# A change to a kernel

A Trainium2 kernel in Tile for eight cores. Each change is traced through the code before it is run; then its result is given, and at the end why.

## The inputs

From the reference program:

~~~python
D_MODEL = 1024
BATCH = 1
SEQ = 256
DEPTH = 1
HEAD_DIM = 64
MOBA_HEADS = D_MODEL // 128
MOBA_WIDTH = MOBA_HEADS * HEAD_DIM
DIFF_HEADS = D_MODEL // 256
DIFF_QK_WIDTH = DIFF_HEADS * 2 * HEAD_DIM
DIFF_VDIM = 2 * HEAD_DIM
DIFF_WIDTH = DIFF_HEADS * DIFF_VDIM
MIX_WIDTH = MOBA_WIDTH + DIFF_WIDTH
IN_WIDTH = 4 * MOBA_WIDTH + 2 * DIFF_QK_WIDTH + 2 * DIFF_WIDTH
MOBA_BLOCK = 256
MOBA_TOPK = 3
MOBA_QCHUNK = 32
DIFF_QBLOCK = 128
NORM_EPS = 1e-6
NEG_INF = -1e30
kernel_name = "hymba_moba_diffattn_alibi_block"
_drawn_inputs = setup_float32
def setup_float32(seed: int = 0) -> dict:
    key = jax.random.key(0)
    ks = jax.random.split(key, 13)
    f32 = jnp.float32
    nrm = lambda k, shape: jax.random.normal(k, shape, dtype=f32)
    return {
        "x": nrm(ks[0], (BATCH, SEQ, D_MODEL)),
        "norm_g": 1.0 + 0.02 * nrm(ks[1], (DEPTH, D_MODEL)),
        "w_in": nrm(ks[2], (DEPTH, D_MODEL, IN_WIDTH)) * D_MODEL ** -0.5,
        "moba_q_norm": 1.0 + 0.02 * nrm(ks[3], (DEPTH, HEAD_DIM)),
        "moba_k_norm": 1.0 + 0.02 * nrm(ks[4], (DEPTH, HEAD_DIM)),
        "diff_q_norm": 1.0 + 0.02 * nrm(ks[5], (DEPTH, HEAD_DIM)),
        "diff_k_norm": 1.0 + 0.02 * nrm(ks[6], (DEPTH, HEAD_DIM)),
        "lambda_q1": 0.1 * nrm(ks[7], (DEPTH, HEAD_DIM)),
        "lambda_k1": 0.1 * nrm(ks[8], (DEPTH, HEAD_DIM)),
        "lambda_q2": 0.1 * nrm(ks[9], (DEPTH, HEAD_DIM)),
        "lambda_k2": 0.1 * nrm(ks[10], (DEPTH, HEAD_DIM)),
        "diff_subln": 1.0 + 0.02 * nrm(ks[11], (DEPTH, DIFF_VDIM)),
        "w_out": nrm(ks[12], (DEPTH, MIX_WIDTH, D_MODEL)) * MIX_WIDTH ** -0.5,
    }
def setup_float32(seed=0):
    import zlib
    import numpy as np
    out = dict(_drawn_inputs(seed))
    spreads = {}
    factors = {'norm_g': 4.009,
     'moba_q_norm': 8.0,
     'moba_k_norm': 8.0,
     'diff_q_norm': 8.0,
     'diff_k_norm': 8.0,
     'lambda_q1': 25.992,
     'lambda_k1': 40.624,
     'lambda_q2': 21.78,
     'lambda_k2': 32.977,
     'diff_subln': 24.467}
    for name, (base, spread) in spreads.items():
        noise = np.random.default_rng([zlib.crc32(name.encode()), seed]).standard_normal(out[name].shape)
        drawn = base * np.exp(spread * noise) if base else spread * noise
        out[name] = __import__('jax').numpy.asarray(drawn.astype(out[name].dtype))
    for name, factor in factors.items():
        out[name] = (out[name] * factor).astype(out[name].dtype)
    return out
def setup_inputs():
    return {k: jnp.asarray(v).astype(jnp.bfloat16) for k, v in setup_float32(0).items()}
~~~

## The kernel

This version passes the check below.

~~~python
import numpy as np
import concourse.bass as bass
from concourse import mybir
BF = mybir.dt.bfloat16
F16 = mybir.dt.float16
F32 = mybir.dt.float32
F32R = mybir.dt.float32r
ALU = mybir.AluOpType
ACT = mybir.ActivationFunctionType
AX = mybir.AxisListType
ET = mybir.EngineType
GROUPS = [list(range(8))]
EPS = 1e-6
LAMBDA_INIT = 0.2
NEG = -1e30
WS = 16.0
def input_shard_spec():
    return {
        "w_in": (None, None, "core_a"),
        "w_out": (None, None, ("core_a", "core_b", "hbm")),
    }
def _core_table():
    rows = np.zeros((8, 128, 8), np.float32)
    for i in range(8):
        f, j = divmod(i, 4)
        if f == 0:
            s0, s1 = 2.0 ** -(2 * j + 1), 2.0 ** -(2 * j + 2)
        else:
            s0 = s1 = 2.0 ** (-2.0 * (j + 1))
        rows[i, :, 0] = f
        rows[i, :, 1] = 1 - f
        rows[i, :, 2] = s0
        rows[i, :, 3] = s1
        rows[i, :, 4] = f / 128.0
        rows[i, :, 5] = f * EPS + (1 - f)
    return rows
def kernel(tc, ins, outs):
    nc = tc.nc
    table = nc.inline_tensor(_core_table(), name="core_table")
    with (
        tc.sbuf_pool(name="sb", bufs=1) as sb,
        tc.psum_pool(name="ps", bufs=1) as ps,
        tc.manual_schedule(engines={ET.PE, ET.Activation, ET.DVE, ET.SP, ET.Pool}),
    ):
        _body(tc, nc, ins, outs, table, sb, ps)
def _body(tc, nc, ins, outs, table, sb, ps):
    x, w_in, w_out, out = ins["x"], ins["w_in"], ins["w_out"], outs[0]
    V, S, P, T = nc.vector, nc.scalar, nc.gpsimd, nc.tensor
    S.preload_act_table_set("natural_log_exp_and_others")
    x_sb = sb.tile([128, 2, 1024], BF, name="x_sb")
    for t in range(2):
        nc.sync.dma_start(out=x_sb[:, t, :], in_=x[0, t * 128:(t + 1) * 128, :])
    g8 = sb.tile([128, 8], BF, name="g8")
    nc.sync.dma_start(out=g8[:], in_=ins["norm_g"][0].rearrange("(p c) -> p c", c=8))
    lamv = sb.tile([128, 4, 64], BF, name="lamv")
    pid_a = S.partition_id()
    j_a = S.snap(pid_a % 4)
    pid_s = nc.sync.partition_id()
    j_s = nc.sync.snap(pid_s % 4)
    wv = w_in[0].rearrange("(p c) (s j e) -> p c s j e", c=8, s=4, j=4)
    wqk = sb.tile([128, 2, 8, 128], BF, name="wqk")
    wvg = sb.tile([128, 2, 8, 128], BF, name="wvg")
    def load_w(eng, j, s, dst, a=0, b=8):
        eng.dma_start(out=dst[:, a:b, :], in_=wv[:, a:b, s, bass.ds(j, 1), :].rearrange("p c o e -> p c (o e)"))
    for a in (0, 4):
        load_w(S, j_a, 1, wqk[:, 1, :, :], a, a + 4)
    for a in (0, 4):
        load_w(nc.sync, j_s, 0, wqk[:, 0, :, :], a, a + 4)
    ct = sb.tile([128, 8], F32, name="ct")
    nc.sync.dma_start(out=ct[:], in_=table[bass.ds(pid_s, 1), :, :].rearrange("o p k -> (o p) k"))
    for r, nm_ in enumerate(("lambda_q1", "lambda_k1", "lambda_q2", "lambda_k2")):
        nc.sync.dma_start(out=lamv[:, r, :], in_=ins[nm_][:, :].to_broadcast([128, 64]))
    for sl, d in ((3, 1), (2, 0)):
        for a in (0, 4):
            load_w(nc.sync, j_s, sl, wvg[:, d, :, :], a, a + 4)
    wo = sb.tile([128, 8, 128], BF, name="wo")
    for r in range(0, 8, 2):
        nc.sync.dma_start(out=wo[:, r:r + 2, :], in_=w_out[0, r * 128:(r + 2) * 128, :].rearrange("(r p) e -> p r e", p=128))
    zero = sb.tile([128, 128], BF, name="zero")
    V.memset(zero[:], 0.0)
    rows = sb.tile([128, 128], BF, name="rows")
    V.memset(rows[:], 0.0)
    zwide = sb.tile([128, 512], BF, name="zwide")
    P.memset(zwide[:], 0.0)
    blk = sb.tile([128, 128], BF, name="blk")
    V.memset(blk[:], 0.0)
    V.memset(blk[0:64, 0:64], 1.0)
    V.memset(blk[64:128, 64:128], 1.0)
    one1 = sb.tile([128, 128], BF, name="one1")
    V.memset(one1[:], 1.0)
    ones = sb.tile([128, 128], BF, name="ones")
    V.memset(ones[:], 1.0)
    pid_v = V.partition_id()
    o32 = sb.tile([128, 128], BF, name="o32")
    V.memset(o32[:], 1.0 / 32.0)
    ident = sb.tile([128, 128], F16, name="ident")
    P.memset(ident[:], 1.0)
    P.affine_select(out=ident[:], in_=ident[:], pattern=[[-1, 128]], compare_op=ALU.is_equal, fill=0.0, base=0, channel_multiplier=1)
    identb = sb.tile([128, 128], BF, name="identb")
    V.tensor_copy(identb[:], ident[:])
    for r, nm_ in enumerate(("moba_q_norm", "moba_k_norm", "diff_q_norm", "diff_k_norm")):
        P.dma_start(out=rows[r:r + 1, :].rearrange("o (h d) -> o h d", h=2), in_=ins[nm_][:, :].unsqueeze(1).to_broadcast([1, 2, 64]))
    P.dma_start(out=rows[4:5, :], in_=ins["diff_subln"][:, :])
    dist = sb.tile([128, 256], BF, name="dist")
    P.iota(dist[:], pattern=[[1, 256]], base=-128, channel_multiplier=-1, allow_small_or_imprecise_dtypes=True)
    P.affine_select(out=dist[:, 128:256], in_=dist[:, 128:256], pattern=[[-1, 128]], compare_op=ALU.is_ge, fill=NEG, base=0, channel_multiplier=1)
    slope = sb.tile([128, 2, 128], F16, name="slope")
    lj = sb.tile([128, 2, 64], F32, name="lj")
    ld = sb.tile([128, 2], F32, name="ld")
    le = sb.tile([128, 2], F32, name="le")
    nl1 = sb.tile([128, 1], F32, name="nl1")
    lv = lamv[:].rearrange("p (h o) d -> p h o d", o=2)
    warm_ps = ps.tile([128, 128], F32, name="warm_ps", tag="E")
    def warm(n):
        for _ in range(n):
            T.matmul(warm_ps[:], zero[:], zero[:], start=True, stop=True)
    warm(22)
    sp = sb.tile([128, 2, 2], F32, name="sp")
    ms = sb.tile([128, 2], F32, name="ms")
    junk = sb.tile([128, 2, 1024], BF, name="junk")
    rstd = sb.tile([128, 2], F32, name="rstd")
    epsd = sb.tile([128, 2, 128], BF, name="epsd")
    xT = sb.tile([128, 8, 256], BF, name="xT")
    xg = sb.tile([128, 8, 256], BF, name="xg")
    xa_ps = [ps.tile([128, 4, 128], BF, name=f"xa_ps{t}", tag=f"A{t}") for t in range(2)]
    xb_ps = [ps.tile([128, 4, 128], BF, name=f"xb_ps{t}", tag=f"B{t}") for t in range(2)]
    g8f = sb.tile([128, 8], F32, name="g8f")
    g8w = sb.tile([128, 8], F32, name="g8w")
    wqkg = sb.tile([128, 2, 8, 128], F16, name="wqkg")
    TS = (slice(0, 128), slice(128, 256))
    CUT = (512, 560)
    def sumsq_act(t):
        S.activation(junk[:, t, 0:CUT[t]], x_sb[:, t, 0:CUT[t]], ACT.Square, scale=1.0 / 32.0, accum_out=sp[:, t, 0:1])
    def sumsq_dve(t):
        V.scalar_tensor_tensor(out=junk[:, t, CUT[t]:1024], in0=x_sb[:, t, CUT[t]:1024], scalar=1.0 / 1024.0, in1=x_sb[:, t, CUT[t]:1024],
                               op0=ALU.mult, op1=ALU.mult, accum_out=sp[:, t, 1:2])
    def x_transpose(t):
        xv = x_sb[:, t, :].rearrange("p (d c) -> p c d", c=8)
        for c in range(8):
            T.transpose((xa_ps if c < 4 else xb_ps)[t][:, c % 4, :], xv[:, c, :], identb[:])
    def w_act(s, c):
        S.activation(wqkg[:, s, c, :], wqk[:, s, c, :], ACT.Copy, scale=g8w[:, c:c + 1])
    def w_dve(s, c):
        V.tensor_scalar(out=wqkg[:, s, c, :], in0=wqk[:, s, c, :], scalar1=g8w[:, c:c + 1], scalar2=None, op0=ALU.mult)
    def w_pool(s, c):
        P.tensor_scalar(out=wqkg[:, s, c, :], in0=wqk[:, s, c, :], scalar1=g8w[:, c:c + 1], scalar2=1.0, op0=ALU.mult, op1=ALU.mult)
    def xg_act(c):
        S.activation(xg[:, c, :], xT[:, c, :], ACT.Copy, scale=g8f[:, c:c + 1])
    def xg_dve(c):
        V.tensor_scalar(out=xg[:, c, :], in0=xT[:, c, :], scalar1=g8f[:, c:c + 1], scalar2=None, op0=ALU.mult)
    def xg_pool(c):
        P.tensor_scalar(out=xg[:, c, :], in0=xT[:, c, :], scalar1=g8f[:, c:c + 1], scalar2=1.0, op0=ALU.mult, op1=ALU.mult)
    x_transpose(0)
    x_transpose(1)
    sumsq_act(0)
    sumsq_dve(0)
    V.tensor_scalar(out=g8w[:], in0=g8[:], scalar1=WS, scalar2=None, op0=ALU.mult)
    V.tensor_copy(g8f[:], g8[:])
    S.copy(xT[:, 0:4, TS[0]], xa_ps[0][:])
    V.tensor_copy(xT[:, 4:8, TS[0]], xb_ps[0][:])
    sumsq_act(1)
    sumsq_dve(1)
    S.copy(xT[:, 0:4, TS[1]], xa_ps[1][:])
    V.tensor_copy(xT[:, 4:8, TS[1]], xb_ps[1][:])
    w_pool(1, 0)
    w_pool(1, 1)
    w_dve(1, 2)
    w_dve(1, 3)
    w_pool(1, 4)
    w_act(1, 7)
    xg_act(0)
    w_dve(1, 5)
    V.scalar_tensor_tensor(out=ms[:], in0=sp[:, :, 0], scalar=EPS, in1=sp[:, :, 1], op0=ALU.add, op1=ALU.add)
    w_dve(1, 6)
    xg_pool(2)
    w_pool(0, 0)
    w_act(0, 1)
    for t in range(2):
        V.tensor_scalar(out=epsd[:, t, :], in0=identb[:], scalar1=ms[:, t:t + 1], scalar2=64.0 * EPS * WS * WS, op0=ALU.mult, op1=ALU.mult)
    w_dve(0, 2)
    w_dve(0, 3)
    small_ps = ps.tile([128, 5], F32, name="small_ps", tag="A1")
    k_ps = ps.tile([128, 256], F32, name="k_ps", tag="C")
    q_ps = [ps.tile([128, 128], F32, name=f"q_ps{t}", tag=f"B{t}") for t in range(2)]
    ssk_ps = ps.tile([128, 256], F32, name="ssk_ps", tag="A0")
    ssq_ps = [ps.tile([128, 128], F32, name=f"ssq_ps{t}", tag="DW"[t]) for t in range(2)]
    ssk, ssq = ssk_ps[:], (ssq_ps[0][:], ssq_ps[1][:])
    KORDER = (0, 1, 2, 3, 4, 7, 5, 6)
    QORDER = (2, 3, 1, 0, 6, 5, 7, 4)
    def proj_q(t, a, b):
        for c in QORDER[a:b]:
            T.matmul(q_ps[t][:], wqkg[:, 0, c, :], xT[:, c, TS[t]], start=(c == QORDER[0]), stop=(c == QORDER[-1]))
    def add_eps(dst, src):
        T.matmul(dst, one1[:], src, start=True, stop=False)
    s_ps = [[None, None], [None, None]]
    p_sb = [sb.tile([128, 2, 128 * (t + 1)], F16, name=f"p_sb{t}") for t in range(2)]
    def score_bias(t, c):
        s_ps[t][c] = ps.tile([128, 128 * (t + 1)], F32, name=f"s_ps{t}{c}", tag=("A1", "D", "W", "A0")[2 * t + c])
        T.matmul(s_ps[t][c][:], slope[:, c, :], dist[:, 128 - t * 128:256], start=True, stop=False)
    def score(t, c):
        kn = 128 * (t + 1)
        T.matmul(s_ps[t][c][:], qT[c * 64:(c + 1) * 64, TS[t]], kT[c * 64:(c + 1) * 64, 0:kn], start=False, stop=True)
    XORDER = (2, 0, 1, 7, 3, 4, 6, 5)
    def proj_v(t):
        for c in XORDER:
            T.matmul(v_ps[t][:], xg[:, c, TS[t]], wvg[:, 0, c, :], start=(c == XORDER[0]), stop=(c == XORDER[-1]))
    cols = sb.tile([128, 5], F32, name="cols")
    gains = sb.tile([128, 4], F32, name="gains")
    gqk = sb.tile([128, 1], F32, name="gqk")
    hgain = sb.tile([128, 1], F32, name="hgain")
    sq = sb.tile([128, 2, 256], BF, name="sq")
    rs = sb.tile([128, 2, 256], F32, name="rs")
    kT = sb.tile([128, 256], F16, name="kT")
    qT = sb.tile([128, 256], F16, name="qT")
    nlam = sb.tile([128, 1], F32, name="nlam")
    inv = sb.tile([128, 1], F32, name="inv")
    al = sb.tile([128, 2], F32, name="al")
    oeps = sb.tile([128, 1], F32, name="oeps")
    identa = sb.tile([128, 2, 128], F16, name="identa")
    for c in KORDER:
        T.matmul(k_ps[:], wqkg[:, 1, c, :], xT[:, c, :], start=(c == KORDER[0]), stop=(c == KORDER[-1]))
    S.activation(sq[:, 1, :], k_ps[:], ACT.Square)
    add_eps(ssk, epsd[:])
    for t in range(2):
        add_eps(ssq[t], epsd[:, t, :])
    proj_q(0, 0, 4)
    proj_q(1, 0, 4)
    T.matmul(ssk, blk[:], sq[:, 1, :], start=False, stop=True)
    w_pool(0, 4)
    w_act(0, 5)
    S.activation(rstd[:], ms[:], ACT.Ln)
    S.activation(rstd[:], rstd[:], ACT.Exp, scale=-0.5)
    w_dve(0, 6)
    w_dve(0, 7)
    proj_q(0, 4, 8)
    T.matmul(small_ps[:, 0:5], rows[:], ident[:, 0:5], start=True, stop=True)
    proj_q(1, 4, 8)
    xr = sb.tile([128, 2, 128], BF, name="xr")
    xg_dve(1)
    V.tensor_tensor(out=lj[:], in0=lv[:, :, 0, :], in1=lv[:, :, 1, :], op=ALU.mult)
    V.tensor_copy(xr[:], x_sb[:, :, bass.ds(pid_v * 128, 128)])
    V.reduce_sum(ld[:], lj[:], axis=AX.X)
    V.tensor_copy(cols[:], small_ps[:, 0:5])
    V.scalar_tensor_tensor(out=gains[:, 0:1], in0=cols[:, 0:1], scalar=ct[:, 1:2], in1=cols[:, 1:2], op0=ALU.mult, op1=ALU.mult)
    V.scalar_tensor_tensor(out=gains[:, 1:2], in0=cols[:, 2:3], scalar=ct[:, 0:1], in1=cols[:, 3:4], op0=ALU.mult, op1=ALU.mult)
    for c in range(2):
        P.tensor_scalar(out=slope[:, c, :], in0=ident[:], scalar1=ct[:, 2 + c:3 + c], scalar2=1.0, op0=ALU.mult, op1=ALU.mult)
    rd = sb.tile([128, 2, 128], F16, name="rd")
    rb_ps = ps.tile([128, 256], F32, name="rb_ps", tag="E")
    rb = sb.tile([128, 256], F32, name="rb")
    for t in range(2):
        P.tensor_scalar(out=rd[:, t, :], in0=identb[:], scalar1=rstd[:, t:t + 1], scalar2=32.0, op0=ALU.mult, op1=ALU.mult)
    for c in (3, 4, 6):
        xg_pool(c)
    def ln_q(t):
        T.matmul(ssq[t], blk[:], sq[:, 0, TS[t]], start=False, stop=True)
        S.activation(rs[:, 0, TS[t]], ssq[t], ACT.Ln)
    def exp_q(t):
        S.activation(rs[:, 0, TS[t]], rs[:, 0, TS[t]], ACT.Exp, scale=-0.5)
    S.activation(rs[:, 1, :], ssk, ACT.Ln, scale=1.0 / 64.0)
    S.activation(sq[:, 0, TS[0]], q_ps[0][:], ACT.Square)
    S.activation(le[:], ld[:], ACT.Exp)
    S.activation(sq[:, 0, TS[1]], q_ps[1][:], ACT.Square)
    V.tensor_scalar(out=nl1[:], in0=le[:, 1:2], scalar1=le[:, 0:1], scalar2=-LAMBDA_INIT, op0=ALU.subtract, op1=ALU.add)
    V.tensor_tensor(out=gqk[:], in0=gains[:, 0:1], in1=gains[:, 1:2], op=ALU.add)
    V.tensor_tensor(out=nlam[:], in0=nl1[:], in1=ct[:, 0:1], op=ALU.mult)
    S.activation(rs[:, 1, :], rs[:, 1, :], ACT.Exp, scale=-0.5)
    ln_q(0)
    ln_q(1)
    for t in range(2):
        exp_q(t)
    score_bias(0, 0)
    score_bias(1, 1)
    score_bias(0, 1)
    score_bias(1, 0)
    T.matmul(rb_ps[:], o32[:], rd[:], start=True, stop=True)
    V.scalar_tensor_tensor(out=kT[:], in0=k_ps[:], scalar=gqk[:, 0:1], in1=rs[:, 1, :], op0=ALU.mult, op1=ALU.mult)
    V.tensor_scalar(out=inv[:], in0=nlam[:], scalar1=-1.0, scalar2=1.0, op0=ALU.mult, op1=ALU.max)
    xg_dve(7)
    V.tensor_tensor(out=inv[:], in0=inv[:], in1=nlam[:], op=ALU.max)
    V.tensor_tensor(out=qT[:, TS[0]], in0=q_ps[0][:], in1=rs[:, 0, TS[0]], op=ALU.mult)
    V.reciprocal(al[:, 0:1], inv[:])
    V.tensor_tensor(out=qT[:, TS[1]], in0=q_ps[1][:], in1=rs[:, 0, TS[1]], op=ALU.mult)
    V.scalar_tensor_tensor(out=al[:, 1:2], in0=nlam[:], scalar=al[:, 0:1], in1=ct[:, 1:2], op0=ALU.mult, op1=ALU.add)
    for c in range(2):
        P.tensor_scalar(out=identa[:, c, :], in0=ident[:], scalar1=al[:, c:c + 1], scalar2=1.0, op0=ALU.mult, op1=ALU.mult)
    P.tensor_tensor(out=oeps[:], in0=al[:, 0:1], in1=al[:, 0:1], op=ALU.mult)
    P.tensor_tensor(out=oeps[:], in0=oeps[:], in1=ct[:, 5:6], op=ALU.mult)
    S.copy(rb[:], rb_ps[:])
    xg_act(5)
    v_ps = [ps.tile([128, 128], F32, name=f"v_ps{t}", tag=("E", "B1")[t]) for t in range(2)]
    for t, c in ((0, 0), (0, 1), (1, 0), (1, 1)):
        score(t, c)
    vs = sb.tile([128, 2, 2, 128], BF, name="vs")
    def v_copies(t):
        for h in range(2):
            hs = slice(64 * h, 64 * h + 64)
            if t == 0:
                S.activation(vs[:, h, t, hs], v_ps[t][:, hs], ACT.Copy, scale=rstd[:, t:t + 1])
            else:
                V.tensor_scalar(out=vs[:, h, t, hs], in0=v_ps[t][:, hs], scalar1=rstd[:, t:t + 1], scalar2=None, op0=ALU.mult)
        for h in range(2):
            hs = slice(64 * h, 64 * h + 64)
            P.tensor_scalar(out=vs[:, 1 - h, t, hs], in0=vs[:, h, t, hs], scalar1=ct[:, 0:1], scalar2=1.0, op0=ALU.mult, op1=ALU.mult)
    nm = sb.tile([128, 2, 2], F32, name="nm")
    rsum = sb.tile([128, 2, 2], F32, name="rsum")
    dg = sb.tile([128, 2, 2, 128], F16, name="dg")
    def row_max(t, c):
        V.tensor_reduce(out=nm[:, t, c:c + 1], in_=s_ps[t][c][:], axis=AX.X, op=ALU.max, negate=True)
    def exp(t, c):
        S.activation(p_sb[t][:, c, :], s_ps[t][c][:], ACT.Exp, bias=nm[:, t, c:c + 1], accum_out=rsum[:, t, c:c + 1])
    def recip(t, c):
        V.reciprocal(rsum[:, t, c:c + 1], rsum[:, t, c:c + 1])
    def diagonal(t, c):
        V.tensor_scalar(out=dg[:, t, c, :], in0=identa[:, c, :], scalar1=rsum[:, t, c:c + 1], scalar2=None, op0=ALU.mult)
    pT0_ps = ps.tile([128, 2, 128], F32, name="pT0_ps", tag="B0")
    pT1_ps = [ps.tile([128, 2, 128], F32, name=f"pT1_ps{c}", tag=("D", "A1")[c]) for c in range(2)]
    pT = [sb.tile([128, 2, t + 1, 128], F16, name=f"pT{t}") for t in range(2)]
    def p_transpose(t, c):
        for kb in range(t + 1):
            dst = pT0_ps[:, c, :] if t == 0 else pT1_ps[c][:, kb, :]
            T.matmul(dst, p_sb[t][:, c, kb * 128:(kb + 1) * 128], dg[:, t, c, :], start=True, stop=True)
    g_ps = ps.tile([128, 256], F32, name="g_ps", tag="C")
    gn = sb.tile([128, 256], F32, name="gn")
    gm = sb.tile([128, 256], F32, name="gm")
    gs = sb.tile([128, 256], F32, name="gs")
    def proj_g(t):
        for c in range(8):
            T.matmul(g_ps[:, TS[t]], wvg[:, 1, c, :], xg[:, c, TS[t]], start=(c == 0), stop=(c == 7))
    P.tensor_scalar(out=gains[:, 2:3], in0=cols[:, 4:5], scalar1=ct[:, 0:1], scalar2=(1.0 - LAMBDA_INIT), op0=ALU.mult, op1=ALU.mult)
    P.tensor_tensor(out=hgain[:], in0=gains[:, 2:3], in1=ct[:, 1:2], op=ALU.add)
    P.tensor_scalar(out=ones[:], in0=ones[:], scalar1=ct[:, 4:5], scalar2=1.0, op0=ALU.mult, op1=ALU.mult)
    row_max(0, 0)
    exp(0, 0)
    row_max(0, 1)
    exp(0, 1)
    row_max(1, 0)
    exp(1, 0)
    row_max(1, 1)
    exp(1, 1)
    V.reciprocal(rsum[:, 0, :], rsum[:, 0, :])
    proj_g(0)
    proj_g(1)
    proj_v(0)
    diagonal(0, 0)
    diagonal(0, 1)
    p_transpose(0, 0)
    p_transpose(0, 1)
    proj_v(1)
    V.tensor_tensor(out=gn[:], in0=g_ps[:], in1=rb[:], op=ALU.mult)
    V.reciprocal(rsum[:, 1, :], rsum[:, 1, :])
    V.tensor_scalar(out=gm[:], in0=gn[:], scalar1=-40.0, scalar2=None, op0=ALU.max)
    warm_ps = ps.tile([128, 512], F32, name="warm1_ps", tag="A0")
    v_copies(0)
    diagonal(1, 0)
    p_transpose(1, 0)
    diagonal(1, 1)
    p_transpose(1, 1)
    T.matmul(warm_ps[:], zero[:], zwide[:], start=True, stop=True)
    S.copy(pT[0][:, :, 0, :], pT0_ps[:])
    S.activation(gm[:], gm[:], ACT.Exp, scale=-1.0)
    v_copies(1)
    S.activation(gm[:], gm[:], ACT.Ln, bias=1.0)
    V.tensor_copy(pT[1][:, 0, :, :], pT1_ps[0][:])
    V.tensor_copy(pT[1][:, 1, :, :], pT1_ps[1][:])
    HALVES = (slice(0, 64), slice(64, 128))
    PIECES = [(t, r) for t in range(2) for r in HALVES]
    every = [sb.tile([128, 8, 64], BF, name=f"every{i}") for i in range(4)]
    yall = [sb.tile([128, 8, 128], BF, name=f"yall{t}") for t in range(2)]
    got = {}
    osq = sb.tile([128, 2, 128], BF, name="osq")
    og = sb.tile([128, 2, 128], F32, name="og")
    ors = sb.tile([128, 2, 128], F32, name="ors")
    mixT = [sb.tile([128, 64], BF, name=f"mixT{i}") for i in range(4)]
    y = [sb.tile([128, 128], BF, name=f"y{i}") for i in range(4)]
    oa_ps = [ps.tile([128, 128], F32, name=f"oa_ps{t}", tag=("B1", "B0")[t]) for t in range(2)]
    ov_ps = [ps.tile([128, 128], F32, name=f"ov_ps{t}", tag=("W", "E")[t]) for t in range(2)]
    os_ps = [ps.tile([128, 128], F32, name=f"os_ps{t}", tag=("C", "D")[t]) for t in range(2)]
    y_ps = [ps.tile([128, 128], F32, name=f"y_ps{i}", tag=("B1", "A1", "W", "B0")[i]) for i in range(4)]
    def values(t):
        n = 2 * (t + 1)
        for dst in (oa_ps[t], ov_ps[t]):
            for i in range(n):
                c, kb = i // (t + 1), i % (t + 1)
                T.matmul(dst[:], vs[:, c, kb, :], pT[t][:, c, kb, :], start=(i == 0), stop=(i == n - 1))
        S.activation(osq[:, t, :], oa_ps[t][:], ACT.Square)
    def sub_ln(t):
        S.activation(ors[:, t, :], os_ps[t][:], ACT.Ln, bias=oeps[:, 0:1])
    def sub_exp(t):
        S.activation(ors[:, t, :], ors[:, t, :], ACT.Exp, scale=-0.5)
    def gated(t):
        V.tensor_tensor(out=og[:, t, :], in0=ov_ps[t][:], in1=gs[:, TS[t]], op=ALU.mult)
    def mix(t):
        for i in (2 * t, 2 * t + 1):
            r = PIECES[i][1]
            V.tensor_tensor(out=mixT[i][:], in0=og[:, t, r], in1=ors[:, t, r], op=ALU.mult)
            got[i] = cc.remote_dma_broadcast_einops(every[i][:], mixT[i][:], remote_sem=cc.sems[i], repeat="R p f -> S p R f")
    with tc.collective(replica_groups=GROUPS, shared_outs=[b[:] for b in every + yall], sems=8) as cc:
        values(0)
        S.activation(gm[:], gm[:], ACT.Exp, scale=-1.0)
        T.matmul(warm_ps[:], zero[:], zwide[:], start=True, stop=True)
        V.scalar_tensor_tensor(out=gs[:], in0=gn[:], scalar=hgain[:, 0:1], in1=gm[:], op0=ALU.mult, op1=ALU.mult)
        T.matmul(os_ps[0][:], ones[:], osq[:, 0, :], start=True, stop=True)
        sub_ln(0)
        values(1)
        sub_exp(0)
        T.matmul(os_ps[1][:], ones[:], osq[:, 1, :], start=True, stop=True)
        gated(0)
        gated(1)
        mix(0)
        sub_ln(1)
        sub_exp(1)
        mix(1)
        for i, (t, r) in enumerate(PIECES):
            T.matmul(y_ps[i][r, :], ident[:, r], xr[:, t, :], start=True, stop=False)
        warm_ps = ps.tile([128, 512], F32, name="warm2_ps", tag="A0")
        for _ in range(4):
            T.matmul(warm_ps[:], zero[:], zwide[:], start=True, stop=True)
        for i, (t, r) in enumerate(PIECES):
            cc.wait_inc(cc.sems[i], got[i], acquire=[every[i][:]])
            for k in range(8):
                T.matmul(y_ps[i][r, :], every[i][:, k, :], wo[:, k, :], start=False, stop=(k == 7))
            S.copy(y[i][r, :], y_ps[i][r, :])
            got[4 + i] = cc.remote_dma_broadcast_einops(yall[t][r], y[i][r, :], remote_sem=cc.sems[4 + i], repeat="R p f -> S p R f")
        for i, (t, r) in enumerate(PIECES):
            cc.wait_inc(cc.sems[4 + i], got[4 + i], acquire=[yall[t][r]])
    for t in range(2):
        for r in (slice(0, 48), slice(48, 128)):
            nc.sync.dma_start(out=out[0, t * 128 + r.start:t * 128 + r.stop, :], in_=yall[t][r].rearrange("p r e -> p (r e)"))
~~~

## The check

Each version is built for the chip and then run in the instruction-level simulator with its race detector on. The run must end, and the outputs must be finite and agree with the reference within bounds. A version can fail by a data race, a semaphore race, a deadlock, NaN or inf, wrong values, a read of memory that it has not written, or a refusal by the build. The simulator fills memory that was never written with NaN and refuses most reads of bytes that still belong to an earlier tile. Tile gives a tile its slot at its first write; tiles of one tag take their slots in the order in which the code first writes them, while other ready work may be reordered; a deadlock over slots is found when the kernel is built. The race detector takes semaphore waits and drains, with what follows from them, as order. Queue order serves between TensorE's matmuls and transposes, except in the row-tile case below; on another engine it does not order a compute instruction's write after an earlier compute instruction's read, whatever the distance. It also counts as data races, when nothing orders them, two engines on one PSUM bank and 32-partition quadrant, reads included; two matmuls from different row tiles of one tiling mode into one bank and quadrant; and two Pool instructions in which different Q7 cores both read or both write the same 16 partitions, the cores being counted from each operand's start partition. A wait on an engine's compute instruction covers its earlier compute instructions. Most reads of SBUF or PSUM bytes last written under another tensor's name are refused, padding included.

## Change 1, to the kernel above

~~~diff
--- before.py
+++ after.py
@@ -1,3 +1,4 @@
+import ml_dtypes
 import numpy as np
 import concourse.bass as bass
 from concourse import mybir
@@ -34,16 +35,19 @@
         rows[i, :, 4] = f / 128.0
         rows[i, :, 5] = f * EPS + (1 - f)
     return rows
+def _ones_table():
+    return np.repeat(np.repeat(_core_table()[:, :1, 4:5], 128, 1), 128, 2).astype(ml_dtypes.bfloat16)
 def kernel(tc, ins, outs):
     nc = tc.nc
     table = nc.inline_tensor(_core_table(), name="core_table")
+    ones_t = nc.inline_tensor(_ones_table(), name="ones_table")
     with (
         tc.sbuf_pool(name="sb", bufs=1) as sb,
         tc.psum_pool(name="ps", bufs=1) as ps,
         tc.manual_schedule(engines={ET.PE, ET.Activation, ET.DVE, ET.SP, ET.Pool}),
     ):
-        _body(tc, nc, ins, outs, table, sb, ps)
-def _body(tc, nc, ins, outs, table, sb, ps):
+        _body(tc, nc, ins, outs, table, ones_t, sb, ps)
+def _body(tc, nc, ins, outs, table, ones_t, sb, ps):
     x, w_in, w_out, out = ins["x"], ins["w_in"], ins["w_out"], outs[0]
     V, S, P, T = nc.vector, nc.scalar, nc.gpsimd, nc.tensor
     S.preload_act_table_set("natural_log_exp_and_others")
@@ -74,8 +78,10 @@
         for a in (0, 4):
             load_w(nc.sync, j_s, sl, wvg[:, d, :, :], a, a + 4)
     wo = sb.tile([128, 8, 128], BF, name="wo")
-    for r in range(0, 8, 2):
-        nc.sync.dma_start(out=wo[:, r:r + 2, :], in_=w_out[0, r * 128:(r + 2) * 128, :].rearrange("(r p) e -> p r e", p=128))
+    ones = sb.tile([128, 128], BF, name="ones")
+    nc.sync.dma_start(out=ones[:], in_=ones_t[bass.ds(pid_s, 1), :, :].rearrange("o p k -> (o p) k"))
+    for a, b in ((0, 3), (3, 6), (6, 8)):
+        nc.sync.dma_start(out=wo[:, a:b, :], in_=w_out[0, a * 128:b * 128, :].rearrange("(r p) e -> p r e", p=128))
     zero = sb.tile([128, 128], BF, name="zero")
     V.memset(zero[:], 0.0)
     rows = sb.tile([128, 128], BF, name="rows")
@@ -88,8 +94,6 @@
     V.memset(blk[64:128, 64:128], 1.0)
     one1 = sb.tile([128, 128], BF, name="one1")
     V.memset(one1[:], 1.0)
-    ones = sb.tile([128, 128], BF, name="ones")
-    V.memset(ones[:], 1.0)
     pid_v = V.partition_id()
     o32 = sb.tile([128, 128], BF, name="o32")
     V.memset(o32[:], 1.0 / 32.0)
@@ -201,8 +205,8 @@
         kn = 128 * (t + 1)
         T.matmul(s_ps[t][c][:], qT[c * 64:(c + 1) * 64, TS[t]], kT[c * 64:(c + 1) * 64, 0:kn], start=False, stop=True)
     XORDER = (2, 0, 1, 7, 3, 4, 6, 5)
-    def proj_v(t):
-        for c in XORDER:
+    def proj_v(t, a=0, b=8):
+        for c in XORDER[a:b]:
             T.matmul(v_ps[t][:], xg[:, c, TS[t]], wvg[:, 0, c, :], start=(c == XORDER[0]), stop=(c == XORDER[-1]))
     cols = sb.tile([128, 5], F32, name="cols")
     gains = sb.tile([128, 4], F32, name="gains")
@@ -238,8 +242,8 @@
     xr = sb.tile([128, 2, 128], BF, name="xr")
     xg_dve(1)
     V.tensor_tensor(out=lj[:], in0=lv[:, :, 0, :], in1=lv[:, :, 1, :], op=ALU.mult)
-    V.tensor_copy(xr[:], x_sb[:, :, bass.ds(pid_v * 128, 128)])
     V.reduce_sum(ld[:], lj[:], axis=AX.X)
+    xg_dve(7)
     V.tensor_copy(cols[:], small_ps[:, 0:5])
     V.scalar_tensor_tensor(out=gains[:, 0:1], in0=cols[:, 0:1], scalar=ct[:, 1:2], in1=cols[:, 1:2], op0=ALU.mult, op1=ALU.mult)
     V.scalar_tensor_tensor(out=gains[:, 1:2], in0=cols[:, 2:3], scalar=ct[:, 0:1], in1=cols[:, 3:4], op0=ALU.mult, op1=ALU.mult)
@@ -275,12 +279,10 @@
     score_bias(1, 0)
     T.matmul(rb_ps[:], o32[:], rd[:], start=True, stop=True)
     V.scalar_tensor_tensor(out=kT[:], in0=k_ps[:], scalar=gqk[:, 0:1], in1=rs[:, 1, :], op0=ALU.mult, op1=ALU.mult)
-    V.tensor_scalar(out=inv[:], in0=nlam[:], scalar1=-1.0, scalar2=1.0, op0=ALU.mult, op1=ALU.max)
-    xg_dve(7)
-    V.tensor_tensor(out=inv[:], in0=inv[:], in1=nlam[:], op=ALU.max)
+    V.tensor_scalar(out=inv[:], in0=nlam[:], scalar1=1.0, scalar2=None, op0=ALU.abs_max)
     V.tensor_tensor(out=qT[:, TS[0]], in0=q_ps[0][:], in1=rs[:, 0, TS[0]], op=ALU.mult)
+    V.tensor_tensor(out=qT[:, TS[1]], in0=q_ps[1][:], in1=rs[:, 0, TS[1]], op=ALU.mult)
     V.reciprocal(al[:, 0:1], inv[:])
-    V.tensor_tensor(out=qT[:, TS[1]], in0=q_ps[1][:], in1=rs[:, 0, TS[1]], op=ALU.mult)
     V.scalar_tensor_tensor(out=al[:, 1:2], in0=nlam[:], scalar=al[:, 0:1], in1=ct[:, 1:2], op0=ALU.mult, op1=ALU.add)
     for c in range(2):
         P.tensor_scalar(out=identa[:, c, :], in0=ident[:], scalar1=al[:, c:c + 1], scalar2=1.0, op0=ALU.mult, op1=ALU.mult)
@@ -291,17 +293,15 @@
     v_ps = [ps.tile([128, 128], F32, name=f"v_ps{t}", tag=("E", "B1")[t]) for t in range(2)]
     for t, c in ((0, 0), (0, 1), (1, 0), (1, 1)):
         score(t, c)
-    vs = sb.tile([128, 2, 2, 128], BF, name="vs")
-    def v_copies(t):
-        for h in range(2):
-            hs = slice(64 * h, 64 * h + 64)
-            if t == 0:
-                S.activation(vs[:, h, t, hs], v_ps[t][:, hs], ACT.Copy, scale=rstd[:, t:t + 1])
-            else:
-                V.tensor_scalar(out=vs[:, h, t, hs], in0=v_ps[t][:, hs], scalar1=rstd[:, t:t + 1], scalar2=None, op0=ALU.mult)
-        for h in range(2):
-            hs = slice(64 * h, 64 * h + 64)
-            P.tensor_scalar(out=vs[:, 1 - h, t, hs], in0=vs[:, h, t, hs], scalar1=ct[:, 0:1], scalar2=1.0, op0=ALU.mult, op1=ALU.mult)
+    vs = sb.tile([128, 2, 4, 64], BF, name="vs")
+    def v_own(t):
+        src = v_ps[t][:].rearrange("p (h e) -> p h e", h=2)
+        if t == 0:
+            S.activation(vs[:, t, 0:4:3, :], src, ACT.Copy, scale=rstd[:, t:t + 1])
+        else:
+            V.tensor_scalar(out=vs[:, t, 0:4:3, :], in0=src, scalar1=rstd[:, t:t + 1], scalar2=None, op0=ALU.mult)
+    def v_other(t):
+        P.tensor_scalar(out=vs[:, t, 1:3, :], in0=vs[:, t, 0:4:3, :], scalar1=ct[:, 0:1], scalar2=1.0, op0=ALU.mult, op1=ALU.mult)
     nm = sb.tile([128, 2, 2], F32, name="nm")
     rsum = sb.tile([128, 2, 2], F32, name="rsum")
     dg = sb.tile([128, 2, 2, 128], F16, name="dg")
@@ -312,7 +312,10 @@
     def recip(t, c):
         V.reciprocal(rsum[:, t, c:c + 1], rsum[:, t, c:c + 1])
     def diagonal(t, c):
-        V.tensor_scalar(out=dg[:, t, c, :], in0=identa[:, c, :], scalar1=rsum[:, t, c:c + 1], scalar2=None, op0=ALU.mult)
+        if t == 0:
+            P.tensor_scalar(out=dg[:, t, c, :], in0=identa[:, c, :], scalar1=rsum[:, t, c:c + 1], scalar2=1.0, op0=ALU.mult, op1=ALU.mult)
+        else:
+            V.tensor_scalar(out=dg[:, t, c, :], in0=identa[:, c, :], scalar1=rsum[:, t, c:c + 1], scalar2=None, op0=ALU.mult)
     pT0_ps = ps.tile([128, 2, 128], F32, name="pT0_ps", tag="B0")
     pT1_ps = [ps.tile([128, 2, 128], F32, name=f"pT1_ps{c}", tag=("D", "A1")[c]) for c in range(2)]
     pT = [sb.tile([128, 2, t + 1, 128], F16, name=f"pT{t}") for t in range(2)]
@@ -324,45 +327,50 @@
     gn = sb.tile([128, 256], F32, name="gn")
     gm = sb.tile([128, 256], F32, name="gm")
     gs = sb.tile([128, 256], F32, name="gs")
+    gh = sb.tile([128, 256], F32, name="gh")
     def proj_g(t):
         for c in range(8):
             T.matmul(g_ps[:, TS[t]], wvg[:, 1, c, :], xg[:, c, TS[t]], start=(c == 0), stop=(c == 7))
     P.tensor_scalar(out=gains[:, 2:3], in0=cols[:, 4:5], scalar1=ct[:, 0:1], scalar2=(1.0 - LAMBDA_INIT), op0=ALU.mult, op1=ALU.mult)
     P.tensor_tensor(out=hgain[:], in0=gains[:, 2:3], in1=ct[:, 1:2], op=ALU.add)
-    P.tensor_scalar(out=ones[:], in0=ones[:], scalar1=ct[:, 4:5], scalar2=1.0, op0=ALU.mult, op1=ALU.mult)
     row_max(0, 0)
     exp(0, 0)
     row_max(0, 1)
     exp(0, 1)
     row_max(1, 0)
     exp(1, 0)
+    recip(0, 0)
     row_max(1, 1)
     exp(1, 1)
-    V.reciprocal(rsum[:, 0, :], rsum[:, 0, :])
+    recip(0, 1)
     proj_g(0)
     proj_g(1)
-    proj_v(0)
     diagonal(0, 0)
     diagonal(0, 1)
+    V.tensor_tensor(out=gn[:], in0=g_ps[:], in1=rb[:], op=ALU.mult)
+    V.tensor_scalar(out=gm[:], in0=gn[:], scalar1=-40.0, scalar2=None, op0=ALU.max)
+    P.tensor_scalar(out=gh[:], in0=gn[:], scalar1=hgain[:, 0:1], scalar2=1.0, op0=ALU.mult, op1=ALU.mult)
+    proj_v(0)
+    v_own(0)
+    v_other(0)
+    S.activation(gm[:], gm[:], ACT.Exp, scale=-1.0)
+    recip(1, 0)
+    diagonal(1, 0)
+    recip(1, 1)
+    proj_v(1, 0, 4)
     p_transpose(0, 0)
     p_transpose(0, 1)
-    proj_v(1)
-    V.tensor_tensor(out=gn[:], in0=g_ps[:], in1=rb[:], op=ALU.mult)
-    V.reciprocal(rsum[:, 1, :], rsum[:, 1, :])
-    V.tensor_scalar(out=gm[:], in0=gn[:], scalar1=-40.0, scalar2=None, op0=ALU.max)
-    warm_ps = ps.tile([128, 512], F32, name="warm1_ps", tag="A0")
-    v_copies(0)
-    diagonal(1, 0)
+    S.copy(pT[0][:, :, 0, :], pT0_ps[:])
+    proj_v(1, 4, 8)
+    diagonal(1, 1)
+    v_own(1)
+    v_other(1)
     p_transpose(1, 0)
-    diagonal(1, 1)
     p_transpose(1, 1)
-    T.matmul(warm_ps[:], zero[:], zwide[:], start=True, stop=True)
-    S.copy(pT[0][:, :, 0, :], pT0_ps[:])
-    S.activation(gm[:], gm[:], ACT.Exp, scale=-1.0)
-    v_copies(1)
     S.activation(gm[:], gm[:], ACT.Ln, bias=1.0)
     V.tensor_copy(pT[1][:, 0, :, :], pT1_ps[0][:])
     V.tensor_copy(pT[1][:, 1, :, :], pT1_ps[1][:])
+    V.tensor_copy(xr[:], x_sb[:, :, bass.ds(pid_v * 128, 128)])
     HALVES = (slice(0, 64), slice(64, 128))
     PIECES = [(t, r) for t in range(2) for r in HALVES]
     every = [sb.tile([128, 8, 64], BF, name=f"every{i}") for i in range(4)]
@@ -373,16 +381,16 @@
     ors = sb.tile([128, 2, 128], F32, name="ors")
     mixT = [sb.tile([128, 64], BF, name=f"mixT{i}") for i in range(4)]
     y = [sb.tile([128, 128], BF, name=f"y{i}") for i in range(4)]
-    oa_ps = [ps.tile([128, 128], F32, name=f"oa_ps{t}", tag=("B1", "B0")[t]) for t in range(2)]
+    oa_ps = [ps.tile([128, 128], F32, name=f"oa_ps{t}", tag=("A0", "B0")[t]) for t in range(2)]
     ov_ps = [ps.tile([128, 128], F32, name=f"ov_ps{t}", tag=("W", "E")[t]) for t in range(2)]
-    os_ps = [ps.tile([128, 128], F32, name=f"os_ps{t}", tag=("C", "D")[t]) for t in range(2)]
+    os_ps = [ps.tile([128, 128], F32, name=f"os_ps{t}", tag=("C", "B1")[t]) for t in range(2)]
     y_ps = [ps.tile([128, 128], F32, name=f"y_ps{i}", tag=("B1", "A1", "W", "B0")[i]) for i in range(4)]
     def values(t):
         n = 2 * (t + 1)
         for dst in (oa_ps[t], ov_ps[t]):
             for i in range(n):
                 c, kb = i // (t + 1), i % (t + 1)
-                T.matmul(dst[:], vs[:, c, kb, :], pT[t][:, c, kb, :], start=(i == 0), stop=(i == n - 1))
+                T.matmul(dst[:], vs[:, kb, c:4:2, :], pT[t][:, c, kb, :], start=(i == 0), stop=(i == n - 1))
         S.activation(osq[:, t, :], oa_ps[t][:], ACT.Square)
     def sub_ln(t):
         S.activation(ors[:, t, :], os_ps[t][:], ACT.Ln, bias=oeps[:, 0:1])
@@ -398,8 +406,8 @@
     with tc.collective(replica_groups=GROUPS, shared_outs=[b[:] for b in every + yall], sems=8) as cc:
         values(0)
         S.activation(gm[:], gm[:], ACT.Exp, scale=-1.0)
-        T.matmul(warm_ps[:], zero[:], zwide[:], start=True, stop=True)
-        V.scalar_tensor_tensor(out=gs[:], in0=gn[:], scalar=hgain[:, 0:1], in1=gm[:], op0=ALU.mult, op1=ALU.mult)
+        for t in range(2):
+            V.tensor_tensor(out=gs[:, TS[t]], in0=gh[:, TS[t]], in1=gm[:, TS[t]], op=ALU.mult)
         T.matmul(os_ps[0][:], ones[:], osq[:, 0, :], start=True, stop=True)
         sub_ln(0)
         values(1)
~~~

### Trace

1. Hunks in order.
 - Import of `ml_dtypes`; new `_ones_table()`, an inline DRAM tensor, passed through `_body`.
 - `ones` is filled by a sync DMA instead of a memset and a Pool scale; `wo` loads in 3 pieces instead of 4.
 - `proj_v(t, a, b)` takes a range of XORDER.
 - `xg_dve(7)` moves earlier; the `xr` copy moves late; `inv` uses `abs_max`; the second `qT` half precedes the reciprocal.
 - `vs` becomes `[128, 2, 4, 64]`; `v_copies` becomes `v_own`/`v_other`.
 - `diagonal(0, c)` moves to Pool; new SBUF tile `gh`; reciprocals are split; projections, transposes and copies are reordered; the warm1 tile in tag A0 and its two matmuls go.
 - Tags: `oa_ps0` B1 to A0, `os_ps1` D to B1; `values` uses `vs[:, kb, c:4:2, :]`.
 - `gs` becomes two products of `gh` and `gm`.

2. Table. `_core_table()[:, :1, 4:5]` is (8,1,1). Two repeats give (8,128,1) and then (8,128,128). Entries are 0 or 1/128, both exact in bf16. Before, `ones` was 1.0 times `ct[:, 4:5]`, the same value. The slice `ones_t[bass.ds(pid_s, 1), :, :]` has the form of the `ct` load, with dtype BF on both sides, so HWDGE needs no cast. The only readers are the two `os_ps` matmuls, much later, and the tile is written whole under its own name.

3. `wo`. Ranges 0-3, 3-6 and 6-8 cover all 8 rows of the middle dimension; DRAM rows are 0-384, 384-768 and 768-1024, each split by 128. Every `wo[:, k, :]` is written once. Closed.

4. `xg_dve(7)` reads `xT[:, 7, :]`, written by the two `V.tensor_copy(xT[:, 4:8, ...])`, and `g8f`; both come earlier. The set of xg producers is still act 0, 5; pool 2, 3, 4, 6; dve 1, 7: all eight chunks, once each.

5. `inv`. Old: max(-n, 1), then max with n, that is max(|n|, 1). New: `abs_max` with 1.0 gives max(|n|, 1). On cores with f=0, n=0 and inv=1, as before. `al[:, 0:1]` is read only after `V.reciprocal`, and `al[:, 1:2]` follows it.

6. Does the new `vs` layout give the same operand? `v_own`: `0:4:3` selects slots 0 and 3, so slot 0 = v(h0) and slot 3 = v(h1). `v_other`: slots 1, 2 take f times slots 0, 3, so slot 1 = f·v(h0) and slot 2 = f·v(h1). `c:4:2` for c=0 picks slots 0, 2: [v0, f·v1]. For c=1, `1:4:2` picks 1, 3: [f·v0, v1]. Old: `vs[:, 0, t]` = [v0, f·v1] and `vs[:, 1, t]` = [f·v0, v1]. Identical, with indices swapped to `[t]` first and `kb` used in that place.

7. Are these operands legal? `src` is `[128, 2, 64]` of a 128-column fp32 PSUM tile; the outputs are `[128, 2, 64]` with a step of 192 elements, inside the 256 of one t. Pool touches only SBUF here. The stationary operand `[128, 2, 64]` has 128 elements at step 128 between runs. Every partition comes from dim 0, which the Trainium skill's SBUF page requires. Moving operands of three dims into a two-dim output already occur (`epsd[:]`, `rd[:]`); for a stationary operand of this shape the skill states no prohibition, and its ISA tensor layout has 4 dims. Whether the slicing of the builder counts `0:4:3` as two is not printed; Python's rule gives two, and any other count would show as a shape mismatch. Some risk remains.

8. `diagonal(0, c)` on Pool: inputs `identa` and `rsum` are SBUF, both operands start at partition 0, so each Q7 core stays on its own 16 partitions. `recip(0, 0)` follows `exp(0, 0)` and `recip(0, 1)` follows `exp(0, 1)`, both before the diagonals. `recip(1, 0)` and `recip(1, 1)` precede `diagonal(1, 0)` and `diagonal(1, 1)`. All four columns are inverted exactly once.

9. `gh` = gn·hgain on Pool, with hgain issued earlier on Pool and gn on DVE. Then gs = gh·gm, where gm goes max, Exp(-), Ln(1+), Exp(-), still in that order. The old product was (gn·hgain)·gm. Both halves of `gs` are written before `gated`. `gn` is not overwritten afterwards, so Pool's read and DVE's `gm` read share it harmlessly.

10. Slots, as sequences of first writes:
 - A0: xa_ps0, ssk, s_ps11, oa_ps0, warm2. s_ps11's last reader is `exp(1, 1)`, before `values(0)`; oa_ps0's is the Square inside `values(0)`, before warm2.
 - B1: xb_ps1, q_ps1, v_ps1, os_ps1, y_ps0. v_ps1's last reader is `v_own(1)`; os_ps1's is `sub_ln(1)`, issued before the y_ps matmuls.
 - B0: q_ps0, pT0, oa_ps1, y_ps3. The `S.copy(pT[0]...)` precedes `values(1)`.
 - D: ssq0, s_ps01, pT1_ps0, nothing after.
 - W: s_ps10, ov_ps0, y_ps2. E: rb_ps, v_ps0, ov_ps1. C: k_ps, g_ps, os_ps0. A1: s_ps00, pT1_ps1, y_ps1.
 In each, every access of the older tile stands in the code before the newer tile's first write, so waits point backwards and no cycle forms.

11. Could PE stall behind something issued later? PE order: proj_g, proj_v(0), proj_v(1, 0, 4), p_transpose(0), proj_v(1, 4, 8), p_transpose(1). p_transpose(0) needs Pool's diagonals, which depend on DVE reciprocals, ACT exps and scores, all earlier. Pool's `gh` needs `gn`, which needs proj_g. `v_other(0)` needs `v_own(0)`. No forward edge appears.

12. Split accumulation: proj_v(1) is interrupted by p_transpose(0), which starts groups in B0. The PSUM page says `first_mm` clears only its own bank, so the open group in B1 keeps its bits. Start at c=2 (XORDER[0]) lies in the first half and stop at c=5 in the second; each chunk is used once.

13. Bank collisions: v_ps1 is read by DVE only after its last matmul (c=5) through its own tile dependency. Eight tags are eight banks, and slot reuse carries a release. `os_ps1` in B1 waits for a DVE read; PE already needs later DVE work, the pT1 copies, for `values(1)`. Closed.

14. `xr` is copied later but before `T.matmul(y_ps[i][r, :], ident[:, r], xr...)`. `x_sb` is never rewritten and `pid_v` is still defined. The removed warm matmuls had no reader, and the `warm_ps` name is rebound to warm2 before its next use.

15. The remote sends and `wait_inc` lines are untouched. `gh` adds 1 KiB per partition, well away from the limit.

16. No fault was found. The riskiest new access is the strided stationary `vs[:, kb, c:4:2, :]`; its values close by `vs[:, t, 1:3, :]` written from `vs[:, t, 0:4:3, :]` in step 6. A refusal by the builder of that operand or of the uneven slice is the leftover possibility. The forecast is that the version passes.

Verdict before the run: it passes the check (chance of passing: 85 in 100).

### Result

The version was refused by the build.

~~~text
AssertionError: matmul: the stationary operand (lhsT) lowers to [[512, 128], [128, 2], [1, 64]], which must be a [K, M] pattern with exactly one free dimension (got 3 dims including the partition dim); slice or rearrange lhsT so its free dims merge (the compiler back end: "RHS AP can only have one free dimension")
~~~

## Trying a fix

The message names the stationary operand of a matmul: partition step [512, 128], then two free dimensions, [128, 2] and [1, 64], where one is allowed. The row of `vs` has 2·4·64 = 512 elements. The line in `values` that takes `vs[:, kb, c:4:2, :]` picks slots c and c+2, two 64-element runs whose starts lie 128 apart, so they cannot merge. The new slot order v0, f·v0, f·v1, v1 set this off. A repair can put the two halves for each c side by side: v0, f·v1, f·v0, v1. `v_own` may then keep slots 0 and 3; `v_other` must send 0 to 2 and 3 to 1, which its forward slices cannot express, so two Pool instructions serve. No other printed stationary operand has two free runs.

~~~diff
--- before.py
+++ after.py
@@ -302,5 +302,6 @@
             V.tensor_scalar(out=vs[:, t, 0:4:3, :], in0=src, scalar1=rstd[:, t:t + 1], scalar2=None, op0=ALU.mult)
     def v_other(t):
-        P.tensor_scalar(out=vs[:, t, 1:3, :], in0=vs[:, t, 0:4:3, :], scalar1=ct[:, 0:1], scalar2=1.0, op0=ALU.mult, op1=ALU.mult)
+        for h in range(2):
+            P.tensor_scalar(out=vs[:, t, 2 - h, :], in0=vs[:, t, 3 * h, :], scalar1=ct[:, 0:1], scalar2=1.0, op0=ALU.mult, op1=ALU.mult)
     nm = sb.tile([128, 2, 2], F32, name="nm")
     rsum = sb.tile([128, 2, 2], F32, name="rsum")
@@ -391,5 +392,5 @@
             for i in range(n):
                 c, kb = i // (t + 1), i % (t + 1)
-                T.matmul(dst[:], vs[:, kb, c:4:2, :], pT[t][:, c, kb, :], start=(i == 0), stop=(i == n - 1))
+                T.matmul(dst[:], vs[:, kb, 2 * c:2 * c + 2, :].rearrange("p s e -> p (s e)"), pT[t][:, c, kb, :], start=(i == 0), stop=(i == n - 1))
         S.activation(osq[:, t, :], oa_ps[t][:], ACT.Square)
     def sub_ln(t):
~~~

Slots 0-1 give [v0, f·v1] and slots 2-3 give [f·v0, v1], each 128 adjacent elements, and the rearrange merges them into one free dimension. Values match the passing kernel. The two Pool instructions write disjoint slots on each core's own partitions, and no tile grows. The leftover risk is a second fault in the reordered tail, such as a slot or collision problem, which the refusal hid; the trace's walk of the tags speaks against it. Chance of passing: 88 in 100.

The patched version stopped with an error in the simulator.

~~~text
concourse.bass_interp.WorkerFailure: Worker process crashed during simulation: 1 (exit code 1), 2 (exit code 1), 3 (exit code 1), 4 (exit code 1), 5 (exit code 1), 6 (exit code 1), 7 (exit code 1), 8 (exit code 1)
Worker 1 raised NotImplementedError: DVE TensorScalarPtr wait:S[DVE_88]>=35 out=[dt.float32@inv_269_set:[[1, 128], [1, 1]]] in=[dt.float32@nlam_268_set:[[1, 128], [1, 1]], 1] op0=AluOpType.abs_max reverse0=False op1=AluOpType.bypass reverse1=False apply_transpose=False is_tensor_scalar_addr=False is_scalar_tensor_tensor=False is_tensor_tensor_scan=False negate_second_output=False  update:S[DVE_88]++1 layer=timed_kernel: abs_max has no VectorE implementation on trn2 (neuron-cc rejects it); use GpSimd
(The other workers' errors are in this exception's `raised`, and on stderr.)
~~~

### A second try, on top of the first

The first fault is gone: the build accepted the merged stationary operand, and another fault that the refusal hid now shows. Worker 1 stops at a DVE TensorScalarPtr from `nlam` to `inv` with op0 abs_max, which has no VectorE implementation on trn2. The line is `V.tensor_scalar(out=inv[:], in0=nlam[:], scalar1=1.0, scalar2=None, op0=ALU.abs_max)`. Change 1 set it off by putting it in place of two max operations. A repair has to supply max(|n|, 1) by operations that the engine has: max(-n, 1), then the maximum of that and n. The message points to GpSimd, but no printed line runs this operation there; the two VectorE lines ran in the kernel that passes. No other printed line uses abs_max.

~~~diff
--- before.py
+++ after.py
@@ -280,5 +280,6 @@
     T.matmul(rb_ps[:], o32[:], rd[:], start=True, stop=True)
     V.scalar_tensor_tensor(out=kT[:], in0=k_ps[:], scalar=gqk[:, 0:1], in1=rs[:, 1, :], op0=ALU.mult, op1=ALU.mult)
-    V.tensor_scalar(out=inv[:], in0=nlam[:], scalar1=1.0, scalar2=None, op0=ALU.abs_max)
+    V.tensor_scalar(out=inv[:], in0=nlam[:], scalar1=-1.0, scalar2=1.0, op0=ALU.mult, op1=ALU.max)
+    V.tensor_tensor(out=inv[:], in0=inv[:], in1=nlam[:], op=ALU.max)
     V.tensor_tensor(out=qT[:, TS[0]], in0=q_ps[0][:], in1=rs[:, 0, TS[0]], op=ALU.mult)
     V.tensor_tensor(out=qT[:, TS[1]], in0=q_ps[1][:], in1=rs[:, 0, TS[1]], op=ALU.mult)
~~~

Both lines stood in the passing kernel with the same operands, and `V.reciprocal` still reads `inv` after them. With n = 0 the result is 1, with any other n it is max(|n|, 1). No tile or slot changes. Slot waits were already settled at the build; what is still unproved is everything that runs after this instruction: the Pool diagonals, the strided `vs` writes and the reordered accumulation. Nothing in them shows a fault on reading. Chance of passing: 90 in 100.

The patched version passed the check.

The run confirms that the patched version builds and agrees with the reference within bounds; it was not run on a chip. For the check, the patch cures both faults: `lhsT` now has one free dimension, and VectorE runs only operations it has. It gives up two parts of the change: the single Pool instruction of `v_other` and the single instruction for `inv`, each now two. It adds no wait beyond what these instructions need.

## Why change 1 failed

Two rules decide the case, and each comes from its own message. Outside the DoubleRow modes, the stationary operand of a matmul must have exactly one free dimension once its free dims have merged, so two runs serve only where the second continues the first at the same step; the two contiguous runs here would have to be adjacent. Before the change `vs[:, c, kb, :]` was one contiguous run of 128 columns, and the rule held without being stated.

The second rule is that `abs_max` has no VectorE implementation on trn2. The build let the instruction through after the first repair, and the simulator refused it when it came to run. Before the change `inv` was made with `ALU.mult` and `ALU.max` alone. The two faults are independent: the first stopped the build, so the second could not show until the operand was mended.

On a chip. The build refuses this version, so no program exists and nothing reaches a chip.

The trace in hindsight. Step 7 went wrong. It noted "The stationary operand `[128, 2, 64]` has 128 elements at step 128 between runs" and then allowed it because moving operands of three dims occur and the ISA tensor layout has 4 dims. It assumed that what holds for the moving operand holds for the stationary one. Nor do the cited `epsd[:]` and `rd[:]` show separate free dims: each is a whole contiguous `[128, 2, 128]` tile, whose two free dims can merge into one. The stationary operands of the passing kernel, such as `wqkg[:, 0, c, :]`, `one1[:]` and `p_sb[t][:, c, kb * 128:(kb + 1) * 128]`, have a single free dim. That was a hint, not proof.

Step 5 also fell short. Its arithmetic for `abs_max` is right, but it never asked whether VectorE has the operation, which no line of the passing kernel uses. The run of the first patch showed that it does not.

Step 16 named the stationary operand as the riskiest access and left its refusal open, yet forecast a pass; the values of step 6 that it cites do not bear on legality. It said nothing of `abs_max`. Step 10's sequences are incomplete: they leave out `xb_ps0` in B0, `xa_ps1` and `small_ps` in A1, `ssq_ps1` in W and the first `warm_ps` in E. The change does not touch those tiles, and the omission has no part in either message. The patched version keeps the tags of the change and passes.

To carry over. When a change re-lays a tile that feeds the stationary side of a matmul, write out the [step, count] pairs of the slice and check that its free dims merge into one. A moving operand with several free dims is no precedent. When a change brings in an ALU operation that the kernel did not use, check that the engine has it as well as that its arithmetic is right.
